# A change to a kernel

A Trainium2 kernel in Tile. Each change is traced through the code before it is run; then its result is given, and at the end why.

## The inputs

From the reference program:

~~~python
D_MODEL = 2048
BATCH = 1
SEQ = 256
DEPTH = 1
CHUNK = 64
N_MIXERS = 2
N_RWKV = (DEPTH + N_MIXERS - 1) // N_MIXERS
N_MAMBA = DEPTH // N_MIXERS
RWKV_HEAD = 64
RWKV_HEADS = D_MODEL // RWKV_HEAD
LORA_DECAY = 96
LORA_ICLR = 96
LORA_VALUE = 64
LORA_GATE = 256
GN_EPS = 64e-5
SSM_INNER = 2 * D_MODEL
SSM_HEAD = 64
SSM_HEADS = SSM_INNER // SSM_HEAD
SSM_GROUPS = 8
SSM_HPG = SSM_HEADS // SSM_GROUPS
SSM_STATE = 128
SSM_CONV = 4
SSM_BC = SSM_GROUPS * SSM_STATE
SSM_CONV_DIM = SSM_INNER + 2 * SSM_BC
SSM_PROJ = SSM_INNER + SSM_CONV_DIM + SSM_HEADS
FFN_HIDDEN = 5504
FFN_CONV = 3
RMS_EPS = 1e-6
N_MOD = 6
ATTN_WIDTH = D_MODEL // 2
HEAD_DIM = 64
N_Q_HEADS = ATTN_WIDTH // HEAD_DIM
N_KV_HEADS = 2
GROUP = N_Q_HEADS // N_KV_HEADS
KV_WIDTH = N_KV_HEADS * HEAD_DIM
WINDOW = 128
BLOCK = 128
RNN_WIDTH = D_MODEL - ATTN_WIDTH
RNN_HEAD_DIM = 128
N_RNN_HEADS = RNN_WIDTH // RNN_HEAD_DIM
MIX_WIDTH = ATTN_WIDTH + RNN_WIDTH
D_FF = 4 * D_MODEL
EPS = 1e-6
def setup_inputs(seed=0):
    out = dict(first_inputs(seed))
    for name, value in second_inputs(seed + 1).items():
        if name != "x":
            out[name + "_2"] = value
    return out
def setup_inputs(seed=0):
    import zlib
    import numpy as np
    out = dict(_drawn_inputs(seed))
    spreads = {}
    factors = {'rwkv_w1': 3.418,
     'rwkv_w2': 3.391,
     'rwkv_a0': 2.79,
     'rwkv_ln_b': 8.0,
     'ffn_conv_b': 8.0,
     'rnn_lb_logits_2': 8.0,
     'rnn_norm_gain_2': 2.827,
     'attn_sinks_2': 2.728,
     'attn_out_gain_2': 3.177}
    for name, (base, spread) in spreads.items():
        noise = np.random.default_rng([zlib.crc32(name.encode()), seed]).standard_normal(out[name].shape)
        drawn = base * np.exp(spread * noise) if base else spread * noise
        out[name] = jnp.asarray(drawn.astype(out[name].dtype))
    for name, factor in factors.items():
        out[name] = (out[name] * factor).astype(out[name].dtype)
    return out
~~~

## The kernel

This version passes the check below. Parts that the changes do not touch are left out, as marked.

~~~python
from contextlib import ExitStack
import numpy as np
import concourse.bass as bass
import concourse.tile as tile
from concourse import mybir
from concourse._compat import with_exitstack
F32 = mybir.dt.float32
F32R = mybir.dt.float32r
BF16 = mybir.dt.bfloat16
U32 = mybir.dt.uint32
AF = mybir.ActivationFunctionType
ALU = mybir.AluOpType
AX = mybir.AxisListType
PSUM = bass.MemoryType.PSUM
DRAM = bass.MemoryType.DRAM
D = 2048
KD = D // 128
S = 256
NFF = 43
NUP = 64
EPS = 1e-6
GN_EPS = 64e-5
KAPPA = float(np.exp(-0.5))
LN2 = float(np.log(2.0))
R1 = 1040
HQ = 4 * R1
CQ = 2 * HQ
VEC = {}
# ... lines 29 to 38 left out
NVEC = _n
CST = {}
# ... lines 41 to 45 left out
NCST = _n
# ... lines 47 to 52 left out
SLOPE = [float(2.0 ** (-8.0 * i / 16)) for i in range(1, 17)]
# ... lines 54 to 56 left out
    def put(name, v):
        o, w = CST[name]
        a[:, o:o + w] = v
# ... lines 60 to 86 left out
class Kern:
    def __init__(self, ctx, tc, A, phases):
# ... lines 89 to 91 left out
        pool = lambda name, bufs=1, **kw: ctx.enter_context(tc.tile_pool(name=name, bufs=bufs, **kw))
# ... lines 93 to 97 left out
        self.cst = self.cp.tile([128, NCST], F32, name="cst")
        self.vec = self.cp.tile([128, NVEC], F32, name="vec")
        self.sm = self.cp.tile([128, 64], F32, name="sm")
# ... lines 101 to 103 left out
    def c(self, name):
        o, w = CST[name]
        return self.cst[:, o:o + w]
    def v(self, name, i=0, n=1):
        o, _ = VEC[name]
        return self.vec[:, o + i:o + i + n]
    def bank(self, i, shape=(128, 512), name="bk"):
        return self.ps.tile(list(shape), F32, tag=f"b{i}", name=f"{name}{i}")
    def wstart(self, items):
        self.witems = items
        self.wraw, self.wspl = {}, {}
        self.nraw = self.nspl = self.ncur = 0
        self.wb = {"raw": [], "spl": []}
        self.wlate = False
    def wgrow(self, pool, raw, spl):
        for n, k in (("raw", raw), ("spl", spl)):
            o = self.wb[n]
            self.wb[n] = [(pool, f"{n}{len(o) + i}") for i in range(k)] + o
    def wbuf(self, n, dt):
        self.wb[n].append(self.wb[n].pop(0))
        pool, tag = self.wb[n][-1]
        return [pool.tile([128, 1024], d, tag=tag + str(i), bufs=1, name=tag) for i, d in enumerate(dt)]
    def wdma(self):
        j = self.nraw
        if j >= len(self.witems):
            return
        ap, n = self.witems[j]
        t, = self.wbuf("raw", (F32,))
        self.nc.sync.dma_start(out=t[:, :n], in_=ap)
        self.wraw[j] = (t, n)
        self.nraw += 1
    def wsplit(self):
        j = self.nspl
        if j >= len(self.witems):
            return
        while self.nraw <= j:
            self.wdma()
        t, n = self.wraw.pop(j)
        hi, lo = self.wbuf("spl", (F32R, F32R))
        self.nc.scalar.copy(out=hi[:, :n], in_=t[:, :n])
        self.nc.vector.tensor_tensor(out=lo[:, :n], in0=t[:, :n], in1=hi[:, :n].bitcast(F32), op=ALU.subtract)
        self.wspl[j] = (hi, lo)
        self.nspl += 1
    def wahead(self):
        if self.wlate:
            while self.nraw < min(self.nspl + len(self.wb["raw"]), len(self.witems)):
                self.wdma()
        while self.nspl < min(self.ncur + len(self.wb["spl"]) - 1, len(self.witems)):
            self.wsplit()
        while not self.wlate and self.nraw < min(self.nspl + len(self.wb["raw"]), len(self.witems)):
            self.wdma()
    def wnext(self):
        j = self.ncur
        while self.nspl <= j:
            self.wsplit()
        self.ncur += 1
        self.wahead()
        return self.wspl.pop(j)
    def pump(self, n=1):
        for _ in range(n):
            if not self.side:
                return
            g = self.side.pop(0)
            try:
                next(g)
                self.side.append(g)
            except StopIteration:
                pass
    def drain(self):
        while self.side:
            self.pump()
    def flush(self):
        while self.deferred:
            self.deferred.pop(0)()
    def scratch(self):
        return self.hp.tile([128, 4 * D], F32, tag="hl", bufs=2, name="scratch")
    def feat(self, out, xhl, pump=0, every=4):
        nc = self.nc
        for half in range(2):
            hi, lo = self.wnext()
            for k in range(8):
                kc = half * 8 + k
                w = slice(k * 128, k * 128 + 128)
                nc.tensor.matmul(out, lhsT=hi[:, w], rhs=xhl[:, 0, kc, :], start=(kc == 0), stop=False)
                nc.tensor.matmul(out, lhsT=hi[:, w], rhs=xhl[:, 1, kc, :], start=False, stop=False)
                nc.tensor.matmul(out, lhsT=lo[:, w], rhs=xhl[:, 0, kc, :], start=False, stop=(kc == KD - 1))
                if k == 3:
                    self.flush()
                if pump and kc % every == every - 1:
                    self.pump(pump)
    def hilo(self, hi, lo, src, dve_hi=False):
        nc = self.nc
        if dve_hi:
            nc.vector.tensor_copy(out=hi, in_=src)
        else:
            nc.scalar.copy(out=hi, in_=src)
        nc.vector.tensor_tensor(out=lo, in0=src, in1=hi.bitcast(F32), op=ALU.subtract)
    def lnset(self):
        self.nc.scalar.preload_act_table_set("natural_log_exp_and_others")
    def rsqrt_(self, out, src, scale, bias):
        nc = self.nc
        self.lnset()
        nc.scalar.activation(out=out, in_=src, func=AF.Ln, scale=scale, bias=bias)
        nc.scalar.activation(out=out, in_=out, func=AF.Exp, scale=-0.5)
    def xpose(self, wk, tb, src, ssq, ncol, banks, evac):
        nc = self.nc
        rs = wk.tile([128, 1], F32, tag="rs", bufs=2, name="rs")
        nc.vector.tensor_reduce(out=rs, in_=ssq, axis=AX.X, op=ALU.add)
        self.rsqrt_(rs, rs, 1.0 / ncol, self.eps)
        dg = wk.tile([128, 128], F32, tag="dg", bufs=2, name="dg")
        nc.vector.tensor_scalar(out=dg, in0=self.c("ident"), scalar1=rs, scalar2=None, op0=ALU.mult)
        for j in range(ncol // 512):
            pt = self.bank(banks[j % len(banks)], (128, 4, 128), "xp")
# ... lines 217 to 220 left out
    def ssq_(self, wk, src, out):
        j = wk.tile([128, 512], F32, tag="junk", bufs=1, name="junk")
        self.nc.scalar.activation(out=j, in_=src, func=AF.Square, accum_out=out)
    def prep_evac(self, wk, tb, hl, gain, shift):
        nc = self.nc
        t0 = slice(tb * 128, tb * 128 + 128)
        def evac(j, pt, kc0=0):
            if shift is None:
                for i in range(4):
                    kc = j * 4 + i
                    hi = hl[:, 0, kc0 + kc, t0]
                    nc.scalar.activation(out=hi, in_=pt[:, i, :], func=AF.Copy, scale=gain(kc))
                    nc.vector.scalar_tensor_tensor(out=hl[:, 1, kc0 + kc, t0], in0=pt[:, i, :], scalar=gain(kc),
                                                   in1=hi.bitcast(F32), op0=ALU.mult, op1=ALU.subtract)
            else:
                h = wk.tile([128, 4, 128], F32, tag="hb", bufs=2, name="hb")
                for i in range(4):
# ... lines 238 to 241 left out
                    else:
                        nc.scalar.activation(out=h[:, i, :], in_=pt[:, i, :], func=AF.Identity, scale=gain(kc),
                                             bias=shift(kc))
                self.hilo(hl[:, 0, j * 4:j * 4 + 4, t0], hl[:, 1, j * 4:j * 4 + 4, t0], h[:])
        return evac
    def tok_mm(self, acc, hi, lo, shl, kc, tbs, first, last, cols):
        nc = self.nc
        for tb in tbs:
            t0 = slice(tb * 128, tb * 128 + 128)
            for i, ci in enumerate(cols):
                o = acc[tb, ci]
                w = slice(i * 512, i * 512 + 512)
                nc.tensor.matmul(o, lhsT=shl[0][:, t0], rhs=hi[:, w], start=first, stop=False)
                nc.tensor.matmul(o, lhsT=shl[0][:, t0], rhs=lo[:, w], start=False, stop=False)
                nc.tensor.matmul(o, lhsT=shl[1][:, t0], rhs=hi[:, w], start=False, stop=last)
    def epilogue(self, wk, tb, acc, G, xt, then):
        nc = self.nc
        ss = wk.tile([128, 4], F32, tag="ess", bufs=2, name="ess")
        for cb in range(4):
            self.ssq_(wk, acc[tb, cb][:], ss[:, cb:cb + 1])
        rs = wk.tile([128, 1], F32, tag="rs", bufs=2, name="rs")
        nc.vector.tensor_reduce(out=rs, in_=ss, axis=AX.X, op=ALU.add)
        self.rsqrt_(rs, rs, 1.0 / D, self.eps)
        for cb in range(4):
            w = slice(cb * 512, cb * 512 + 512)
            z = wk.tile([128, 512], F32, tag="z", bufs=2, name="z")
# ... lines 268 to 271 left out
    def ada_start(self, groups, new, ahead):
        self.aitems = [(g, i) for g in groups for i in range(8)]
        self.anew, self.aready = new, []
        for _ in range(ahead):
            self.aload()
    def aload(self):
        if self.aitems:
            g, i = self.aitems.pop(0)
            t = self.anew()
            self.nc.sync.dma_start(out=t, in_=self.A["ada"][g, i])
            self.aready.append(t)
    def ada_group(self, acc, ps, rows, share):
        nc = self.nc
        fresh = True
        if not rows:
            nc.tensor.matmul(ps, lhsT=self.zb[:], rhs=self.zb[:, 0:4], start=True, stop=False)
        pstart = rows
        for i in range(8):
            t = self.aready.pop(0)
            for e in range(2):
                kc = 2 * i + e
                sk = self.s[:, kc:kc + 1]
                w = slice(e * 512, e * 512 + 512)
                if share(kc):
                    if rows:
                        nc.tensor.matmul(ps, lhsT=sk.broadcast_to([128, 128]), rhs=t[:, w], start=pstart, stop=False)
                        pstart = False
                    else:
                        for j in range(4):
                            o = e * 512 + j * 128
                            nc.tensor.matmul(ps[:, j:j + 1], lhsT=t[:, o:o + 128], rhs=sk, start=False, stop=False)
                elif fresh:
                    nc.vector.tensor_scalar(out=acc, in0=t[:, w], scalar1=sk, scalar2=None, op0=ALU.mult)
                    fresh = False
                else:
                    nc.vector.scalar_tensor_tensor(out=acc, in0=t[:, w], scalar=sk, in1=acc, op0=ALU.mult, op1=ALU.add)
            self.aload()
            yield
        one = self.c("ones")
        if rows:
            nc.tensor.matmul(ps, lhsT=one, rhs=acc, start=pstart, stop=False)
        else:
            for j in range(4):
                nc.tensor.matmul(ps[:, j:j + 1], lhsT=acc[:, j * 128:j * 128 + 128], rhs=one[:, 0:1], start=False,
                                 stop=(j == 3))
    def ada_gate(self, wk, row, G, acc, banks, share):
        nc = self.nc
        nc.gpsimd.dma_start(out=G, in_=self.A["rows"][row + 2, :].partition_broadcast(128))
        for cb in range(4):
            w = slice(cb * 512, cb * 512 + 512)
            bt = wk.tile([2, 512], F32, tag="btrow", bufs=1, name="btrow")
            nc.sync.dma_start(out=bt[:], in_=self.A["rows"][row:row + 2, w])
            p = self.bank(banks[cb % len(banks)], (128, 512), "gr")
            yield from self.ada_group(acc, p[:], True, share)
            nc.tensor.matmul(p[:], lhsT=self.c("ones")[0:2, :], rhs=bt[:], start=False, stop=True)
            nc.vector.tensor_tensor(out=G[:, w], in0=p[:], in1=G[:, w], op=ALU.mult)
            yield
    def ada_cols(self, acc, banks, share):
        nc = self.nc
        for out, b, t in ((self.Bf, "b_shf", "t_shf"), (self.Af, "b_scf", "t_scf")):
            nc.vector.tensor_tensor(out=out[:], in0=self.v(b, 0, 16), in1=self.v(t, 0, 16), op=ALU.add)
            for q in range(4):
                p = self.bank(banks[q % len(banks)], (128, 4), "ac")
                yield from self.ada_group(acc, p[:], False, share)
                o = out[:, q * 4:q * 4 + 4]
                nc.vector.tensor_tensor(out=o, in0=p[:], in1=o, op=ALU.add)
                yield
        nc.vector.scalar_tensor_tensor(out=self.Af[:], in0=self.Af[:], scalar=1.0, in1=self.v("nffn", 0, 16),
                                       op0=ALU.add, op1=ALU.mult)
    def views(self, s, o, n, k):
        i = [0]
        def get():
            i[0] += 1
            q = o + (i[0] - 1) % k * n
            return s[:, q:q + n]
        return get
    def run(self):
# ... lines 349 to 359 left out
        items = []
        feat = lambda w: [(w[:, 0:1024], 1024), (w[:, 1024:2048], 1024)]
        if "rwkv" in ph:
            for k in range(16):
                items += [(A["w_r"][k, :, 0:1024], 1024), (A["w_r"][k, :, 1024:1792], 768)]
            for i in (14, 15):
                items += feat(A["w_rkv"][0, i])
            for i in range(4):
                items += feat(A["lora1"][i])
            for g in range(8):
                for m in (1, 2):
                    items += feat(A["w_rkv"][m, 2 * g]) + feat(A["w_rkv"][m, 2 * g + 1])
                items.append((A["lora2"][g], 1024))
            for p in range(2):
                items += [(A["w_o"][k * 128:k * 128 + 128, p * 1024:p * 1024 + 1024], 1024) for k in range(16)]
        tokw = lambda w, k: [(w[k * 128:k * 128 + 128, p * 1024:p * 1024 + 1024], 1024) for p in range(2)]
        if "ffn" in ph:
            for i in range(NFF):
                items += feat(A["ffn_in"][i]) + feat(A["ffn_in"][i + NFF])
            for k in range(NFF):
                items += tokw(A["ffn_out"], k)
        if "mix" in ph:
# ... lines 382 to 385 left out
            for i in order:
                items += feat(A["w_in2"][i])
            for p in range(2):
                items += [(A["w_out2"][k * 128:k * 128 + 128, p * 1024:p * 1024 + 1024], 1024) for k in range(16)]
        if "mlp" in ph:
            for i in range(NUP):
                items += feat(A["w_up"][i])
            for k in range(NUP):
                items += tokw(A["w_down"], k)
# ... lines 395 to 397 left out
        self.zb = self.cp.tile([128, 128], BF16, name="zb")
        nc.vector.memset(self.zb[:], 0.0)
        self.Am, self.Bm = (self.cp.tile([128, 16], F32, name=n) for n in ("Am", "Bm"))
        self.Af, self.Bf = (self.cp.tile([128, 16], F32, name=n) for n in ("Af", "Bf"))
        self.hl = None
        if "rwkv" in ph:
            self.rwkv()
        self.ps = self.ctx.enter_context(tc.tile_pool(name="ps", bufs=1, space=PSUM))
        self.wgrow(self.ctx.enter_context(tc.tile_pool(name="w2", bufs=1)), 1, 0)
        if "rwkv" not in ph:
            self.xt = self.rp.tile([128, 2, D], F32, tag="r", name="xt")
            nc.sync.dma_start(out=self.xt[:], in_=A["x"].rearrange("(b p) d -> p b d", p=128))
            nc.scalar.preload_act_table_set("natural_log_exp_and_others")
            with tc.tile_pool(name="pre", bufs=1) as wk:
                gain, shift = None, None
                if "ffn" in ph:
                    sc = self.scratch()
                    self.ada_start(range(12, 20), self.views(sc, 2 * D, 1024, 4), 4)
                    for _ in self.ada_cols(sc[:, 0:512], [0], lambda kc: kc % 2):
                        pass
                    gain, shift = self.gain_ffn()
                elif "mix" in ph:
# ... lines 420 to 422 left out
                self.hl = self.hp.tile([128, 2, KD, S], F32R, tag="hl", bufs=2, name="hl")
                for tb in range(2):
                    ss = wk.tile([128, 4], F32, tag="ess", bufs=2, name="ess")
# ... lines 426 to 435 left out
    def gain_ffn(self):
        return (lambda kc: self.Af[:, kc:kc + 1]), (lambda kc: self.Bf[:, kc:kc + 1])
    def finish(self, wk, acc, G, gain, shift, banks=((0, 1, 2, 3), (4, 5, 6, 7))):
        nc = self.nc
        if gain is None:
            hl = None
            for tb in range(2):
                def then(cb, tb=tb):
                    nc.sync.dma_start(out=self.A["out"][tb * 128:tb * 128 + 128, cb * 512:cb * 512 + 512],
                                      in_=self.xt[:, tb, cb * 512:cb * 512 + 512])
                self.epilogue(wk, tb, acc, G, self.xt, then)
            return
        hl = self.hp.tile([128, 2, KD, S], F32R, tag="hl", bufs=2, name="hl")
        for tb in range(2):
            ss = wk.tile([128, 4], F32, tag="ess2", bufs=2, name="ess2")
            def then(cb, tb=tb, ss=ss):
                self.ssq_(wk, self.xt[:, tb, cb * 512:cb * 512 + 512], ss[:, cb:cb + 1])
# ... lines 453 to 455 left out
        self.hl = hl
    def rwkv(self):
        nc, A, tc = self.nc, self.A, self.tc
        with ExitStack() as top:
            hidp = top.enter_context(tc.tile_pool(name="hid", bufs=1))
            self.hid = hidp.tile([128, 4, 2, S], F32R, name="hid")
            with tc.tile_pool(name="hpool", bufs=1) as hp, tc.tile_pool(name="pss", bufs=1, space=PSUM) as self.ps:
                hx = hp.tile([128, KD, S + 1], F32, name="hx")
                self.h, self.hs = hx[:, :, 1:S + 1], hx[:, :, 0:S]
                nc.vector.memset(hx[:, :, 0:1], 0.0)
                self.dx = hp.tile([128, KD, S], F32, name="dx")
                with tc.tile_pool(name="st", bufs=1) as self.wk:
                    xr, xw = self.start()
                with tc.tile_pool(name="m0", bufs=1) as self.wk:
                    self.mixes(xr, xw)
            with ExitStack() as st:
                self.ps = top.enter_context(tc.tile_pool(name="psr", bufs=1, space=PSUM))
                self.scan_pools(st)
                self.jit()
                self.finish_stream("s1", "s2")
            with tc.tile_pool(name="ep", bufs=1) as wk:
                self.wo_tail(wk)
    def newx(self, pool, tag, bufs):
        return pool.tile([128, 2, KD, S], F32R, tag=tag, bufs=bufs, name="mx")
    def mix2(self, n, hl, g):
        nc = self.nc
        t = self.wk.tile([128, 2, S], F32, tag="mt", bufs=2, name="mt")
        for i in range(2):
            kc = g * 2 + i
            nc.vector.scalar_tensor_tensor(out=t[:, i, :], in0=self.dx[:, kc, :], scalar=self.v("mu", n * 16 + kc),
                                           in1=self.h[:, kc, :], op0=ALU.mult, op1=ALU.add)
        self.hilo(hl[:, 0, g * 2:g * 2 + 2, :], hl[:, 1, g * 2:g * 2 + 2, :], t[:])
    def start(self):
        nc, A, wk = self.nc, self.A, self.wk
        h, dx = self.h, self.dx
        x0 = self.rp.tile([128, 2, D], F32, tag="r", name="x0")
        for tb in range(2):
            nc.sync.dma_start(out=x0[:, tb, :], in_=A["x"][tb * 128:tb * 128 + 128, :])
        self.ada_start(range(8), lambda: wk.tile([128, 1024], F32, tag="ada", bufs=6, name="ada")[:], 6)
        acc = wk.tile([128, 2, 512], F32, name="acc")
        bt = wk.tile([128, 2, 16], F32, name="bt")
        nc.vector.tensor_tensor(out=bt[:, 0, :], in0=self.v("b_shm", 0, 16), in1=self.v("t_shm", 0, 16), op=ALU.add)
        nc.vector.scalar_tensor_tensor(out=bt[:, 1, :], in0=self.v("b_scm", 0, 16), scalar=1.0,
                                       in1=self.v("t_scm", 0, 16), op0=ALU.add, op1=ALU.add)
        nc.scalar.preload_act_table_set("natural_log_exp_and_others")
        for tb in range(2):
            ss = wk.tile([128, 4], F32, tag="ess", bufs=2, name="ess")
            for cb in range(4):
                self.ssq_(wk, x0[:, tb, cb * 512:cb * 512 + 512], ss[:, cb:cb + 1])
            def evac(j, pt, tb=tb):
                nc.scalar.copy(out=h[:, j * 4:j * 4 + 4, tb * 128:128 + tb * 128], in_=pt[:])
            self.xpose(wk, tb, x0[:, tb, :], ss[:], D, [0, 1, 2, 3], evac)
        self.wahead()
        self.wlate = True
        xr, xw = self.newx(self.hp, "hl", 2), self.newx(self.hp, "hl", 2)
        cols = self.bank(7, (128, 8, 2, 2), "ac")
        rb = [self.bank(i, (128, 2, S), "r") for i in range(7)]
        for b in rb:
            nc.tensor.matmul(b[:].rearrange("p a b -> p (a b)"), lhsT=self.zb[:],
                             rhs=self.zb[:].unsqueeze(1).broadcast_to([128, 4, 128]), start=True, stop=False)
        def products(g):
            for kc in (2 * g, 2 * g + 1):
                for o, n in ((0, 8), (8, 6)):
                    hi, lo = self.wnext()
                    for q in range(n):
                        ft = o + q
                        w = slice(q * 128, q * 128 + 128)
                        out = rb[ft // 2][:, ft % 2, :]
                        e = kc == KD - 1 and ft % 2 == 1
                        nc.tensor.matmul(out, lhsT=hi[:, w], rhs=xr[:, 0, kc, :], start=False, stop=False)
                        nc.tensor.matmul(out, lhsT=hi[:, w], rhs=xr[:, 1, kc, :], start=False, stop=False)
                        nc.tensor.matmul(out, lhsT=lo[:, w], rhs=xr[:, 0, kc, :], start=False, stop=e)
                        if q % 5 == 4:
                            yield
        def prep(g):
            ab = wk.tile([128, 2, 2], F32, tag="ab", bufs=2, name="ab")
            w = slice(2 * g, 2 * g + 2)
            nc.vector.tensor_tensor(out=ab, in0=cols[:, g], in1=bt[:, :, w], op=ALU.add)
            nc.vector.tensor_tensor(out=ab[:, 1, :], in0=ab[:, 1, :], in1=self.v("nmix", 2 * g, 2), op=ALU.mult)
            for i in range(2):
                nc.scalar.activation(out=h[:, 2 * g + i, :], in_=h[:, 2 * g + i, :], func=AF.Identity,
                                     scale=ab[:, 1, i:i + 1], bias=ab[:, 0, i:i + 1])
            nc.vector.tensor_tensor(out=dx[:, w, :], in0=self.hs[:, w, :], in1=h[:, w, :], op=ALU.subtract)
            self.mix2(0, xr, g)
        pr = iter(())
        for g in range(8):
            for i, _ in enumerate(self.ada_group(acc[:, g % 2, :], cols[:, g].rearrange("p a b -> p (a b)"), False,
                                                 lambda kc: kc % 4 == 3)):
                if i > 1:
                    next(pr, None)
                if i == 3 and g:
                    self.mix2(3, xw, g - 1)
            for _ in pr:
                pass
            prep(g)
            pr = products(g)
        self.wlate = False
        self.mix2(3, xw, 7)
        for _ in pr:
            pass
        rr = self.r = self.rp.tile([128, KD, S], F32, tag="r", name="r")
        for i, b in enumerate(rb):
            self.deferred.append(lambda i=i, b=b: nc.scalar.copy(out=rr[:, 2 * i:2 * i + 2, :], in_=b[:]))
        return xr, xw
    def mixes(self, xr, xw):
        nc, wk, hid = self.nc, self.wk, self.hid
        def mix(n, hl):
            for g in range(8):
                self.mix2(n, hl, g)
                if g % 2:
                    yield
        xa = self.newx(wk, "mx0", 1)
        self.side = [mix(4, xa)]
        for ft in (14, 15):
            p = self.bank(7, (128, S), "r")
            self.feat(p[:], xr, pump=1, every=8)
            self.deferred.append(lambda p=p, ft=ft: nc.scalar.copy(out=self.r[:, ft, :], in_=p[:]))
        self.flush()
        xg = self.newx(self.hp, "hl", 2)
        self.side.append(mix(5, xg))
        def lora(i, x, func, scale):
            p = self.bank(i % 3, (128, S), "l")
            self.feat(p[:], x, pump=1, every=4)
            t = wk.tile([128, S], F32, tag="lt", bufs=2, name="lt")
            nc.scalar.activation(out=t, in_=p[:], func=AF.Tanh, scale=scale) if func else nc.scalar.copy(out=t, in_=p[:])
            if scale == 0.5:
                nc.vector.tensor_scalar(out=t, in0=t, scalar1=0.5, scalar2=0.5, op0=ALU.mult, op1=ALU.add)
            self.hilo(hid[:, i, 0, :], hid[:, i, 1, :], t)
        lora(0, xw, True, 1.0)
        xk = self.newx(self.hp, "hl", 2)
        lora(1, xa, False, 1.0)
        self.drain()
        self.side.append(mix(1, xk))
        lora(2, xg, True, 0.5)
        lora(3, xg, True, 0.5)
        xv = self.newx(self.hp, "hl", 2)
        self.side.append(mix(2, xv))
        self.drain()
        nc.scalar.preload_act_table_set("natural_log_exp_and_others")
        self.xk, self.xv = xk, xv
    def scan_pools(self, st):
        tc, nc = self.tc, self.nc
        self.sp = st.enter_context(tc.tile_pool(name="sc", bufs=1))
        z = self.T([64, 8, 64], "y")
        nc.vector.memset(z[:], 0.0)
        self.img = {}
        for i in range(2):
            for n in "PT":
                t = self.img[n, i] = self.dr.tile([1, 8 * CQ], F32, name=f"img{n}{i}")
                for hd in range(2):
                    nc.sync.dma_start(out=self.rows(t, hd), in_=z[:])
        self.Ep = self.T([128, 8, 65], "Ep")
        nc.vector.memset(self.Ep[:, :, 0:1], 1.0)
        self.half = self.T([128, 3, 16], "half")
        for i, n in enumerate(("w0", "a0", "k_a")):
            nc.vector.tensor_scalar(out=self.half[:, i, :], in0=self.v(n, 0, 16), scalar1=0.5, scalar2=None,
                                    op0=ALU.mult)
    def rows(self, t, hd):
        return bass.AP(tensor=t[:].tensor, offset=t[:].offset + hd * HQ, ap=[[64, 64], [CQ, 8], [1, 64]])
    def blocks(self, t):
        return bass.AP(tensor=t[:].tensor, offset=t[:].offset, ap=[[R1, 64], [64, 16], [1, 16]])
    def T(self, shape, tag, bufs=1):
        return self.sp.tile(list(shape), F32, tag=tag, bufs=bufs, name=tag)
    def misc(self, shape, name="mi"):
        i = self.miscb[self.nmisc % len(self.miscb)]
        self.nmisc += 1
        return self.bank(i, shape, name)
    def step(self, name, now=True):
        g = self.strm.get(name)
        if g is None:
            return False
        if not now and self.rest.get(name, 0) > 0:
            self.rest[name] -= 1
            return True
        try:
            self.rest[name] = (next(g) or 1) - 1
            return True
        except StopIteration:
            self.strm[name] = None
            return False
    def finish_stream(self, *names):
        while any([self.step(n) for n in names]):
            pass
    def jit(self):
        nc = self.nc
# ... lines 641 to 645 left out
        def nextbank(name):
            nonlocal nb
            nb += 1
            return self.bank((nb - 1) % 3, (128, 2, S), name)
        for g in range(8):
            f = self.gr[g] = {}
            j = 0
            def pump():
                nonlocal j
                self.step(("s2", "s1")[j % 2], False)
                j += 1
            for n, x in (("k", self.xk), ("v", self.xv)):
                p = nextbank("p" + n)
                for i in range(2):
                    self.feat_p(p[:, i, :], x, pump)
                def ev(n=n, p=p, f=f):
                    t = f[n] = self.T([128, 2, S], n)
                    nc.scalar.copy(out=t, in_=p[:])
                self.deferred.append(ev)
            hi, lo = self.wnext()
            for n, cols in (("w", (0,)), ("a", (1,)), ("g", (2, 3))):
                p = nextbank("z" + n)
                for i in range(2):
                    for m, ci in enumerate(cols):
                        w = slice((ci * 2 + i) * 128, (ci * 2 + i) * 128 + 128)
                        h = self.hid[:, ci]
                        e = m == len(cols) - 1
                        nc.tensor.matmul(p[:, i, :], lhsT=hi[:, w], rhs=h[:, 0, :], start=(m == 0), stop=False)
                        nc.tensor.matmul(p[:, i, :], lhsT=hi[:, w], rhs=h[:, 1, :], start=False, stop=False)
                        nc.tensor.matmul(p[:, i, :], lhsT=lo[:, w], rhs=h[:, 0, :], start=False, stop=e)
                self.flush()
                def ev(n=n, p=p, f=f, g=g):
                    t = f[n] = self.T([128, 2, S], "z" + n, 2 if n == "g" else 1)
                    if n == "g":
                        nc.scalar.copy(out=t, in_=p[:])
                        return
                    for i in range(2):
                        q = 0 if n == "w" else 1
                        nc.scalar.activation(out=t[:, i, :], in_=p[:, i, :], func=AF.Tanh, scale=0.5,
                                             bias=self.half[:, q, 2 * g + i:2 * g + i + 1])
                self.deferred.append(ev)
            self.finish_stream("s1", "s2")
            if g > 0:
# ... lines 689 to 691 left out
        self.wo(0)
    def feat_p(self, out, xhl, pump):
        nc = self.nc
        for half in range(2):
            hi, lo = self.wnext()
            for k in range(8):
# ... lines 698 to 702 left out
                if kc == 2:
                    self.flush()
                pump()
    def s1(self, g):
        nc, f = self.nc, self.gr[g]
        T = self.T
# ... lines 709 to 720 left out
        C = T([128, 2, S], "C")
# ... lines 722 to 728 left out
        rn = C
        nc.vector.tensor_scalar(out=rn, in0=p[:], scalar1=1e-24, scalar2=None, op0=ALU.max)
        self.lnset()
        nc.scalar.activation(out=rn, in_=rn, func=AF.Ln, scale=65536.0)
# ... lines 733 to 741 left out
        LA = f["LA"] = T([128, 8, 128], "LA", 2)
        LB = f["LB"] = T([128, 8, 128], "LB", 2)
# ... lines 744 to 746 left out
        nc.vector.scalar_tensor_tensor(out=LA[:, :, 0:64], in0=c8(kkr[:]), scalar=-2.0, in1=Ep[:, :, 0:64],
                                       op0=ALU.mult, op1=ALU.mult)
        nc.scalar.copy(out=LB[64:128], in_=LA[64:128])
        ecl = f["ecl"] = T([128, 8], "ecl", 2)
        nc.scalar.copy(out=ecl, in_=Ep[:, :, 64])
        yield 2
        nc.vector.scalar_tensor_tensor(out=kb[:, :, 0:64], in0=c8(ta[:]), scalar=1.0, in1=c8(kkr[:]), op0=ALU.add,
# ... lines 754 to 767 left out
        for i in range(2):
            for hd, L in ((0, LA), (1, LB)):
# ... lines 770 to 776 left out
                mb = lambda s, w: mk[s, w].unsqueeze(1).broadcast_to([64, 4, w.stop - w.start])
                nc.scalar.copy(out=Aa[hs, cs, :], in_=p[0:64, :, 0:64])
                nc.vector.tensor_tensor(out=Aq[hs, cs, :], in0=p[0:64, :, 64:128], in1=mb(slice(0, 64), slice(64, 128)),
                                        op=ALU.mult)
# ... lines 781 to 787 left out
        au = self.dr.tile([1, 8 * CQ], F32, tag="au", bufs=2, name="au")
# ... lines 789 to 791 left out
        G = T([64, 16, 16], "G")
        nc.sync.dma_start(out=G[:], in_=self.blocks(au))
        yield 2
        P = T([64, 16, 16], "PG")
# ... lines 796 to 811 left out
        for n, src in both:
            d = f[n] = T([128, 8, 64], n + "m", 2 if n == "P" else 1)
            for hd in range(2):
                nc.sync.dma_start(out=d[hd * 64:hd * 64 + 64], in_=self.rows(self.img[n, g % 2], hd))
        while self.chain < g - 1:
            assert self.step("s2")
        kA = f["kA"] = T([128, 8, 64], "kA")
        kB = f["kB"] = T([128, 8, 64], "kB")
        for i in range(2):
            cs = slice(i * 4, i * 4 + 4)
            p = self.misc((128, 4, 128))
            for c in range(4):
                nc.tensor.transpose(p[:, c, :], kb[:, i * 4 + c, :], self.c("ident"))
            nc.scalar.copy(out=kA[:, cs, :], in_=p[:, :, 0:64])
            nc.scalar.copy(out=kB[0:64, cs, :], in_=p[64:128, :, 64:128])
            nc.scalar.copy(out=kB[64:128, cs, :], in_=p[0:64, :, 64:128])
            yield
        p = self.misc((128, 2, 2, 128))
# ... lines 830 to 832 left out
        VA = f["VA"] = T([128, 2, 4, 64], "VA")
        VB = f["VB"] = T([128, 2, 4, 64], "VB")
        nc.gpsimd.memset(VA[0:64, :, 0, :], 0.0)
        nc.gpsimd.memset(VB[64:128, :, 0, :], 0.0)
        for o in range(2):
            src = slice(o * 64, o * 64 + 64)
            nc.scalar.copy(out=VA[64:128, :, o::2, :], in_=p[src, :, :, 0:64])
            nc.scalar.copy(out=VB[0:64, :, o::2, :], in_=p[src, :, :, 64:128])
        yield
    def per_head(self, out, lhsT, rhs):
        for c in range(8):
            for hd in range(2):
                h = slice(hd * 64, hd * 64 + 64)
                self.nc.tensor.matmul(out[h, c, :], lhsT=lhsT[h, c, :], rhs=rhs[h, c, :], start=True, stop=True)
    def s2(self, g):
# ... lines 848 to 850 left out
        for lev in ("lev16", "lev32"):
            p = self.misc((128, 8, 64))
            self.per_head(p, Aa, Tt)
            Y = self.T([128, 8, 64], "Y")
# ... lines 855 to 857 left out
            if lev == "lev16":
                pt = self.misc((128, 8, 64))
                self.per_head(pt, P, Y)
                nc.vector.tensor_tensor(out=Tt, in0=pt[:], in1=Tt, op=ALU.add)
            pp = self.misc((128, 8, 64))
            self.per_head(pp, Y, P)
            nc.vector.tensor_tensor(out=P, in0=pp[:], in1=P, op=ALU.add)
            yield 2
        Aq, ecl = f["Aq"], f["ecl"]
        HD = ((slice(0, 64), f["LA"], f["VA"], f["kA"]), (slice(64, 128), f["LB"], f["VB"], f["kB"]))
# ... lines 868 to 871 left out
        for c in range(4):
            ch = self.ps.tile([128, 2, 512], F32, tag="b67", name="ch")
# ... lines 874 to 877 left out
            U = self.T([128, 2, 64], "U", 2)
            nc.scalar.copy(out=U, in_=ch[:, :, 0:64])
            yield
            for i in range(2):
                for h, L, V, k in HD:
                    nc.tensor.matmul(ch[h, i, 64:128], lhsT=P[h, i * 4 + c, :], rhs=U[h, i, :], start=True, stop=True)
            for i in range(2):
                for h, L, V, k in HD:
                    nc.tensor.matmul(yT[h, i, c, :], lhsT=V[:, i, c, :], rhs=L[:, i * 4 + c, 64:128], start=False,
                                     stop=False)
                    if c and c < 3:
                        nc.tensor.matmul(ch[h, i, 128:192], lhsT=id_[h, h], rhs=V[h, i, c, :], start=True, stop=False)
            for h, L, V, k in HD:
                nc.scalar.copy(out=V[h, :, c, :], in_=ch[h, :, 64:128])
            yield
            for i in range(2):
# ... lines 894 to 910 left out
        nc.scalar.copy(out=y, in_=yT[:].rearrange("p f c t -> p f (c t)"))
# ... lines 912 to 916 left out
        nc.scalar.copy(out=y, in_=p[:])
# ... lines 918 to 931 left out
    def wo(self, p):
        nc = self.nc
        if p == 0:
            self.miscb = [4]
            self.acc = {}
            self.yhl = self.hp.tile([128, 2, KD, S], F32R, tag="hl", bufs=2, name="yhl")
# ... lines 938 to 940 left out
        else:
            q = self.ps.tile([128, 2, 512], F32, tag="b67", name="wo67")
# ... lines 943 to 945 left out
        acc, yhl = self.acc, self.yhl
        for kc in range(KD):
# ... lines 948 to 965 left out
    def wo_tail(self, wk):
        nc, A = self.nc, self.A
        self.xt = self.rp.tile([128, 2, D], F32, tag="r", name="xt")
        nc.gpsimd.dma_start(out=self.xt[:], in_=A["x"].rearrange("(b p) d -> p b d", p=128))
        sc = self.scratch()
        G = sc[:, 0:D]
        self.ada_start(range(8, 20 if "ffn" in self.phases else 12), self.views(sc, 3 * D, 1024, 2), 2)
        share = lambda kc: kc % 2
        for _ in self.ada_gate(wk, 0, G, sc[:, D:D + 512], [4, 5], share):
# ... lines 975 to 982 left out
    def tok_all(self, wk, nk, src, splits=3):
        acc = {(tb, cb): self.bank(tb * 4 + cb, (128, 512), "ta") for tb in range(2) for cb in range(4)}
        sp = {}
        def split(kc):
            t = sp[kc] = wk.tile([128, 2, S], F32R, tag="shl", bufs=splits, name="shl")
            self.hilo(t[:, 0, :], t[:, 1, :], src(kc))
        for kc in range(nk):
# ... lines 990 to 1004 left out
    def ffn(self):
        nc, tc = self.nc, self.tc
        hl = self.hl
        sc = self.scratch()
        G = sc[:, 0:D]
        with tc.tile_pool(name="ff", bufs=1) as gp:
            g = gp.tile([128, NFF, S], F32, name="g")
            with tc.tile_pool(name="fw", bufs=1) as wk:
                self.ada_start(range(20, 24), self.views(sc, 2 * D, 1024, 4), 4)
                self.side = [self.ada_gate(wk, 3, G, sc[:, D:D + 512], [6, 7], lambda kc: False)]
                def conv(p, i):
                    y = wk.tile([128, S], F32, tag="y", bufs=3, name="y")
                    cw = lambda j: self.v("cw", j * 86 + i)
                    nc.scalar.activation(out=y, in_=p[:], func=AF.Identity, scale=cw(2), bias=self.v("cb", i))
                    for j in (1, 0):
                        d = 2 - j
                        nc.vector.scalar_tensor_tensor(out=y[:, d:], in0=p[:, 0:S - d], scalar=cw(j), in1=y[:, d:],
                                                       op0=ALU.mult, op1=ALU.add)
                    return y
                gate = {}
                def ev_gate(p, i):
                    y = conv(p, i)
                    nc.scalar.activation(out=y, in_=y, func=AF.Silu)
                    gate[i] = y
                def ev_val(p, i):
                    y = conv(p, i + NFF)
                    nc.vector.tensor_tensor(out=g[:, i, :], in0=gate.pop(i), in1=y, op=ALU.mult)
# ... lines 1032 to 1038 left out
            with tc.tile_pool(name="fe", bufs=1) as wk:
# ... lines 1040 to 1042 left out
    def mix(self):
        nc, tc, A = self.nc, self.tc, self.A
        hl = self.hl
        with tc.tile_pool(name="mx", bufs=1) as wk:
            self.wk = wk
            c2 = wk.tile([128, NCST2], F32, name="c2")
            nc.sync.dma_start(out=c2[:], in_=A["cst2"])
            self.c2 = lambda n: c2[:, CST2[n][0]:CST2[n][0] + CST2[n][1]]
            G = wk.tile([128, D], F32, name="G2")
            nc.gpsimd.dma_start(out=G[:], in_=A["rows"][6, :].partition_broadcast(128))
            self.mhl = self.hp.tile([128, 2, KD, S], F32R, tag="hl", bufs=2, name="mhl")
            lb = wk.tile([128, 40], F32, name="lb")
# ... lines 1055 to 1067 left out
            self.nsink = wk.tile([128, 16], F32, name="nsink")
            nc.vector.tensor_scalar(out=self.nsink[:], in0=self.v("sink", 0, 16), scalar1=-1.0, scalar2=None,
                                    op0=ALU.mult)
            self.otok = wk.tile([128, 2, 1024], F32, name="otok")
# ... lines 1072 to 1117 left out
        for _ in range(2):
# ... lines 1119 to 1131 left out
    def M(self, shape, tag, bufs=1):
        return self.wk.tile(list(shape), F32, tag=tag, bufs=bufs, name=tag)
# ... lines 1134 to 1177 left out
    def misc2(self, shape):
        return self.misc(shape)
    def _avt(self):
        nc = self.nc
        p = self.misc((128, 2, 128))
        for b in range(2):
            nc.tensor.transpose(p[:, b, :], self.va[:, b * 128:b * 128 + 128], self.c("ident"))
        self.vt = self.M([128, 2, 128], "vt")
        nc.scalar.copy(out=self.vt, in_=p[:])
        yield
# ... lines 1188 to 1216 left out
        nc.scalar.copy(out=t, in_=p[:])
# ... lines 1218 to 1228 left out
    def _attn_out(self):
        for tb in range(2):
            ss = self.M([128, 2], "ass", 2)
            for i in range(2):
                self.ssq_(self.wk, self.otok[:, tb, i * 512:i * 512 + 512], ss[:, i:i + 1])
            yield
            self.xpose(self.wk, tb, self.otok[:, tb, :], ss[:], 1024, self.miscb,
                       self.prep_evac(self.wk, tb, self.mhl, lambda kc: self.v("attng", kc), None))
            yield
        self.adone = 8
    def _hgrn(self, h, d):
        nc = self.nc
        QF0, f, v, gate = d[0], d[1], d[2], d[3]
        KB = self.M([128, S], "KB")
        nc.vector.tensor_scalar(out=KB, in0=f, scalar1=-1.0, scalar2=1.0, op0=ALU.mult, op1=ALU.add)
        QF = self.M([128, S], "QF")
# ... lines 1245 to 1250 left out
        nc.scalar.copy(out=vt, in_=p[:])
# ... lines 1252 to 1296 left out
        nc.scalar.copy(out=o, in_=pf)
# ... lines 1298 to 1307 left out
    def mlp(self):
        nc, tc, A = self.nc, self.tc, self.A
        hl = self.hl
        sc = self.scratch()
        G = sc[:, 0:D]
        nc.gpsimd.dma_start(out=G, in_=A["rows"][7, :].partition_broadcast(128))
        with tc.tile_pool(name="up", bufs=1) as up:
            u = up.tile([128, NUP, S], F32, name="u")
            def ev(p, i):
                nc.scalar.activation(out=u[:, i, :], in_=p[:], func=AF.Relu)
                nc.vector.tensor_tensor(out=u[:, i, :], in0=u[:, i, :], in1=u[:, i, :], op=ALU.mult)
# ... lines 1319 to 1323 left out
            with tc.tile_pool(name="me", bufs=1) as wk:
                acc = self.tok_all(wk, NUP, lambda kc: u[:, kc, :])
                self.finish(wk, acc, G, None, None)
def layout(I):
    f = lambda n: np.asarray(I[n], np.float32) if np.asarray(I[n]).dtype != np.float32 else np.asarray(I[n])
    col = lambda v: np.ascontiguousarray(np.asarray(v).reshape(-1, 128).T)
    def feat(w):
        k, n = w.shape
        return np.ascontiguousarray(w.reshape(k // 128, 128, n // 128, 128).transpose(2, 1, 0, 3).reshape(n // 128, 128, k))
    def padc(w, n):
        return np.concatenate([w, np.zeros((w.shape[0], n - w.shape[1]), np.float32)], axis=1)
    def padr(w, n):
        return np.concatenate([w, np.zeros((n - w.shape[0], w.shape[1]), np.float32)], axis=0)
# ... lines 1337 to 1379 left out
def rwkv_hgrn_kernel(ctx: ExitStack, tc: tile.TileContext, A, phases=("rwkv", "ffn", "mix", "mlp")):
    with tc.manual_schedule():
        Kern(ctx, tc, A, phases).run()
def kernel(**inputs):
    import concourse.bacc as bacc
    from concourse.bass_utils import run_bass_kernel_spmd
    arrays = {f"in_{n}": a for n, a in layout(inputs).items()}
    nc = bacc.Bacc("TRN2", target_bir_lowering=False, num_devices=1)
    A = {n[3:]: nc.dram_tensor(n, a.shape, mybir.dt.from_np(a.dtype), kind="ExternalInput").ap()
         for n, a in arrays.items()}
    A["out"] = nc.dram_tensor("out", (S, D), F32, kind="ExternalOutput").ap()
    with tile.TileContext(nc) as tc:
        rwkv_hgrn_kernel(tc, A)
    r = run_bass_kernel_spmd(nc, [arrays], core_ids=[0])
    return r.results[0]["out"].reshape(1, S, D)
~~~

## The check

Each version is built for the chip and then run in the instruction-level simulator with its race detector on. The run must end, and the outputs must be finite and agree with the reference within bounds. A version can fail by a data race, a semaphore race, a deadlock, NaN or inf, wrong values, a read of memory that it has not written, or a refusal by the build. The simulator fills memory that was never written with NaN and refuses most reads of bytes that still belong to an earlier tile. Tile gives a tile its slot at its first write; tiles of one tag take their slots in the order in which the code first writes them, while other ready work may be reordered; a deadlock over slots is found when the kernel is built. The race detector takes semaphore waits and drains, with what follows from them, as order. Queue order serves between TensorE's matmuls and transposes, except in the row-tile case below; on another engine it does not order a compute instruction's write after an earlier compute instruction's read, whatever the distance. It also counts as data races, when nothing orders them, two engines on one PSUM bank and 32-partition quadrant, reads included; two matmuls from different row tiles of one tiling mode into one bank and quadrant; and two Pool instructions in which different Q7 cores both read or both write the same 16 partitions, the cores being counted from each operand's start partition. A wait on an engine's compute instruction covers its earlier compute instructions. Most reads of SBUF or PSUM bytes last written under another tensor's name are refused, padding included.

## Change 1, to the kernel above

~~~diff
--- before.py
+++ after.py
@@ -484,7 +484,10 @@
             kc = g * 2 + i
             nc.vector.scalar_tensor_tensor(out=t[:, i, :], in0=self.dx[:, kc, :], scalar=self.v("mu", n * 16 + kc),
                                            in1=self.h[:, kc, :], op0=ALU.mult, op1=ALU.add)
-        self.hilo(hl[:, 0, g * 2:g * 2 + 2, :], hl[:, 1, g * 2:g * 2 + 2, :], t[:])
+        hi = hl[:, 0, g * 2:g * 2 + 2, :]
+        nc.scalar.copy(out=hi, in_=t[:])
+        yield
+        nc.vector.tensor_tensor(out=hl[:, 1, g * 2:g * 2 + 2, :], in0=t[:], in1=hi.bitcast(F32), op=ALU.subtract)
     def start(self):
         nc, A, wk = self.nc, self.A, self.wk
         h, dx = self.h, self.dx
@@ -535,24 +538,32 @@
             for i in range(2):
                 nc.scalar.activation(out=h[:, 2 * g + i, :], in_=h[:, 2 * g + i, :], func=AF.Identity,
                                      scale=ab[:, 1, i:i + 1], bias=ab[:, 0, i:i + 1])
+            yield
             nc.vector.tensor_tensor(out=dx[:, w, :], in0=self.hs[:, w, :], in1=h[:, w, :], op=ALU.subtract)
-            self.mix2(0, xr, g)
-        pr = iter(())
+            yield from self.mix2(0, xr, g)
+            yield
+            todo.append(products(g))
+            yield from self.mix2(3, xw, g)
+        todo = []
+        def product():
+            while todo:
+                try:
+                    next(todo[0])
+                    return
+                except StopIteration:
+                    todo.pop(0)
+        pp = iter(())
         for g in range(8):
-            for i, _ in enumerate(self.ada_group(acc[:, g % 2, :], cols[:, g].rearrange("p a b -> p (a b)"), False,
-                                                 lambda kc: kc % 4 == 3)):
-                if i > 1:
-                    next(pr, None)
-                if i == 3 and g:
-                    self.mix2(3, xw, g - 1)
-            for _ in pr:
-                pass
-            prep(g)
-            pr = products(g)
+            for _ in self.ada_group(acc[:, g % 2, :], cols[:, g].rearrange("p a b -> p (a b)"), False,
+                                    lambda kc: kc % 4 == 3):
+                next(pp, None)
+                product()
+            pp = prep(g)
         self.wlate = False
-        self.mix2(3, xw, 7)
-        for _ in pr:
-            pass
+        for _ in pp:
+            product()
+        while todo:
+            product()
         rr = self.r = self.rp.tile([128, KD, S], F32, tag="r", name="r")
         for i, b in enumerate(rb):
             self.deferred.append(lambda i=i, b=b: nc.scalar.copy(out=rr[:, 2 * i:2 * i + 2, :], in_=b[:]))
@@ -561,9 +572,7 @@
         nc, wk, hid = self.nc, self.wk, self.hid
         def mix(n, hl):
             for g in range(8):
-                self.mix2(n, hl, g)
-                if g % 2:
-                    yield
+                yield from self.mix2(n, hl, g)
         xa = self.newx(wk, "mx0", 1)
         self.side = [mix(4, xa)]
         for ft in (14, 15):
~~~

### Trace

1. The diff by hunk.
   - `mix2`: `hilo` is replaced by `nc.scalar.copy` into `hi`, a `yield`, then the VectorE subtract into `hl[:, 1, ...]`. The function becomes a generator, and tile `t` (tag "mt", bufs=2) lives across the yield.
   - `prep`: becomes a generator. It yields after the activations, after the low half of `xr` and inside each `mix2`; it appends `products(g)` to `todo`, then runs `mix2(3, xw, g)`.
   - The `g` loop of `start`: `prep(g)` now runs inside `ada_group(g + 1)`, with `product()` beside it. Touches PSUM banks 0 to 6 (`rb`), 7 (`cols`), `h`, `dx`, `xr`, `xw`, `acc`.
   - The tail of `start`: drains `pp`, then `todo`.
   - `mix` in `mixes`: `yield from self.mix2(n, hl, g)` replaces a call per group and a yield per second group. Touches `xa`, `xg`, `xk`, `xv`.

2. Is any call of `mix2` left as a plain call, which would now do nothing? The printed callers are `prep` (two, both `yield from`) and `mix` (`yield from`). All three consume the generator. Closed.

3. Does `prep(g)` finish within the next group? Its `next` calls are: 1, `ab` and the two activations; 2, `dx`, the `t` of mix 0 and the high half of `xr`; 3, the low half of `xr`; 4, `todo.append(products(g))`, then `t` and the high half of `xw`; 5, the low half of `xw`, then the end. `ada_group` yields 8 times, so five fit with three idle `next(pp, None)`. For g=7 the tail's `for _ in pp` finishes it. Every `products(g)` is appended after both halves of `xr` for that g are in program order. Closed for `xr` and `xw`.

4. Are weights taken in order, and do all products run? `products(g)` has two kc, each with runs of 8 and 6 that yield once at `q == 4`: 4 yields and an end. `product()` advances only `todo[0]`, so `wnext` is called in the old sequence. In group g+1, calls 4 to 8 are five: four advances and the one that meets the end. For the last group, `while todo: product()` empties the list. The stop at `kc == KD - 1` is thus issued before `rr` and the deferred copies. Closed.

5. `cols`: `prep(g)` reads `cols[:, g]` after the opening matmul of `ada_group(g + 1)` with `start=True` into the same bank 7. Is the data lost? The Trainium skill's PSUM page states that such a matmul clears the bits over the bank, not the data, and that bytes it does not write stay readable by VectorE. The opening matmul writes only the four columns of g+1. Later matmuls of group g+1 have `start=False` on its own columns, whose bits the opening matmul set. Both engines touch the same bank, but Tile tracks dependencies per bank and puts waits between them. The final `acc` matmuls of group g are issued when its generator is exhausted, before `pp = prep(g)`. Closed.

6. `acc[:, g % 2]`: group g+1 uses the other half, and `prep` does not read it. Closed. `ab` (bufs=2) is used wholly before the first yield. Closed.

7. "mt" slots: in `start` one generator at a time holds a `t`. In `mixes`, two generators may each hold one across a yield. `pump` rotates them; on resuming, a generator emits the subtract on its old `t` before it makes a new one. With two slots in rotation the oldest `t` is always the one whose last reader has been emitted. This gives no slot cycle while pumps alternate.

8. Pacing in `mixes`. `mix(4, xa)` is consumed by `self.lora(1, xa, ...)`, spelled `lora(1, xa, False, 1.0)`, with no `drain()` before it; `self.drain()` stands after it. Was completion ensured by the count of yields? Before the change, one yield per two groups: four pumps emitted all eight groups. `feat(..., pump=1, every=8)` pumps at kc=7 and kc=15, so ft=14 and ft=15 give exactly four pumps, and `xa` was wholly written by the end of that loop.

9. The same count now. Each pump runs from one yield to the next, and each group has one yield between its halves:
   - pump 1: g0 high.
   - pump 2: g0 low, g1 high.
   - pump 3: g1 low, g2 high.
   - pump 4: g2 low, g3 high.
   After ft=15 the low half of group 3 and groups 4 to 7 are missing.

10. `self.side.append(mix(5, xg))` makes the list [mix 4, mix 5]. `lora(0, xw, ...)` has `every=4`, so it pumps at kc=3, 7, 11, 15: mix 4, mix 5, mix 4, mix 5. Mix 4 gets pump 5 (g3 low, g4 high) and pump 6 (g4 low, g5 high).

11. `lora(1, xa, ...)` by hand, with pumps after each fourth kc:
   - kc 0 to 3 read groups 0 and 1: written. Pump at kc=3: mix 4, pump 7 (g5 low, g6 high).
   - kc 4 to 7 read groups 2 and 3: written. Pump at kc=7 goes to mix 5.
   - kc 8 to 11 read groups 4 and 5: written, g5 low by pump 7. Pump at kc=11: mix 4, pump 8 (g6 low, g7 high).
   - kc 12 and 13 read group 6: written.
   - kc 14 and 15 read group 7. The high half is written, but the low half, `xa[:, 1, 14:16, :]`, waits for pump 9.
   The pump at kc=15 goes to mix 5. Pump 9 of mix 4 comes only in the `drain()` after `lora(1, ...)`.

12. The matmul at kc=14, `lhsT=hi[:, w], rhs=xhl[:, 1, kc, :]`, is therefore emitted before the subtract that writes `xa[:, 1, 14:16, :]`. Could Tile reorder or wait for the later write? Dependencies follow program order: the later write becomes a write after a read, and cannot feed the earlier matmul. Could earlier bytes be valid? `xa` is a single tile of tag "mx0", bufs=1, in pool "m0", opened after "st" closed; nothing else writes it. Those 2 × 256 columns either still belong to an earlier tile of another pool or were never written.

13. Other places: `lora(2, xg)`, `lora(3, xg)` follow the `drain()`, so `xg` is complete; `mix(1, xk)` and `mix(2, xv)` are drained before `self.xk, self.xv`. No race arises on the unwritten columns, as the late write is ordered after the read by tracking. Left-out `__init__` lines do not alter these counts.

14. Weighing: the reworked `start` closes everywhere traced. The fault in `mixes` is fixed by program order and met on every schedule: the ninth resume of `mix(4, xa)` comes after the last matmuls that need it. Since the simulator refuses stale bytes, and never-written ones are NaN, the expected first failure is a read of memory not written.

Verdict before the run: it reads memory that it has not written, or goes out of bounds (chance of passing: 3 in 100).

### Result

The version read memory that it had not written, or went out of bounds.

~~~text
RuntimeError: Attempt to read data for sbuf tensor mx_1614 (id: 228) accessed memory that's potentially conflicting with
  - rs_131 (line 210, id: 29)
  - dg_136 (line 213, id: 30)
  - junk_169 (line 222, id: 35)
  - rs_171 (line 210, 
~~~

## Trying a fix

Steps 9 to 12 found it: `mx_1614` (id 228) fits `xa`, the only `mx` tile in pool "m0". `rs_131`, `dg_136` and `junk_169` (lines 210, 213, 222) are tiles of the closed pool "st". The printed list is cut. The repair must supply nine resumes before group 7 is read.

~~~diff
--- before.py
+++ after.py
@@ -578,5 +578,5 @@
         for ft in (14, 15):
             p = self.bank(7, (128, S), "r")
-            self.feat(p[:], xr, pump=1, every=8)
+            self.feat(p[:], xr, pump=1, every=4)
             self.deferred.append(lambda p=p, ft=ft: nc.scalar.copy(out=self.r[:, ft, :], in_=p[:]))
         self.flush()
~~~

The two `feat` calls now give eight resumes, all to `mix(4, xa)`, and the first pump of `lora(0, xw, ...)` gives the ninth, so `xa` is complete before `lora(1, xa, ...)`. `xg`, `xk` and `xv` are still completed by `drain()`. Two "mt" slots suffice and no space is added. The remaining risk is a second fault in the reworked `start`, such as the later read of `cols`, though the run got past its products. Chance of passing: 90 in 100.

The patched version passed the check.

The run confirms that the read of unwritten bytes is gone and that no second fault shows in `start`; the patched version was not run on a chip. The patch cures the fault: program order now puts every write of `xa` before `lora(1, xa, ...)`. No part of the change is given up. The guarantee still rests on a count of pumps; a `self.drain()` before `lora(1, xa, ...)` would make it independent of that count.

## Why change 1 failed

Tile tracks dependencies by program order: a write that is emitted after the read cannot feed it, so the ninth resume of `mix(4, xa)` has to be emitted before the matmul at kc=14. Before the change, one yield per two groups made four pumps enough.

The code settles the chip too: the low half of group 7 would be stale bytes, multiplied into the `lora1` product as if a correction; not run.

The trace in hindsight. The verdict before the run was right, and so was its cause. Step 8 decided it, by noticing that completion rested on a count of yields, and steps 9 to 11 counted it. A recount agrees, including that kc 12 and 13 find group 6 complete after the pump at kc=11. The message speaks to step 12's doubt between an earlier tile's bytes and bytes never written: at least some of them belonged to tiles of "st". It does not name the reading instruction, so kc=14 rests on the count; the patched version, which changes only the number of pumps, passed and agrees with it. Steps 3 to 6 found no fault in `start`, and none showed.

To carry over. When a yield is added inside a generator that is advanced by a fixed number of pumps, recount the resumes each one gets, with rotation among generators, up to the first read of what it writes, unless a drain stands before that read.
